# A change to a kernel

A Trainium2 kernel in Tile for eight cores. Each change is traced through the code before it is run; then its result is given, and at the end why.

## The inputs

From the reference program:

~~~python
D_MODEL = 1024
BATCH = 1
SEQ = 2048
DEPTH = 2
CTX_LEN = 256
GRID_W = 64
Q_BLOCK = 128
ROPE_THETA = 10000.0
EPS = 1e-6
A_HEAD_DIM = 128
A_HEADS = D_MODEL // (2 * A_HEAD_DIM)
A_KV_HEADS = A_HEADS // 2
A_WIDTH = A_HEADS * A_HEAD_DIM
A_KV_WIDTH = A_KV_HEADS * A_HEAD_DIM
B_HEAD_DIM = 64
B_HEADS = D_MODEL // (4 * B_HEAD_DIM)
B_QK_WIDTH = B_HEADS * 2 * B_HEAD_DIM
B_WIDTH = B_HEADS * 2 * B_HEAD_DIM
ATTN_WIDTH = A_WIDTH + B_WIDTH
KV_COLS = 2 * A_KV_WIDTH + B_QK_WIDTH + B_WIDTH
ATTN_IN_COLS = KV_COLS + A_WIDTH + B_QK_WIDTH + ATTN_WIDTH
F_GROUPS = 4
F_WIDTH = D_MODEL
F_GROUP_DIM = F_WIDTH // F_GROUPS
N_ATTN_LAYERS = (DEPTH + 1) // 2
N_FOURIER_LAYERS = DEPTH // 2
kernel_name = "hybrid_gqa_diffattn_fourier_dit"
_drawn_inputs = setup_float32
def setup_float32(seed: int = 0) -> dict:
    key = jax.random.key(0)
    ks = jax.random.split(key, 24)
    nrm = lambda k, shape: jax.random.normal(k, shape, dtype=jnp.float32)
    D = D_MODEL
    return {
        "x": nrm(ks[0], (BATCH, SEQ, D)),
        "c": nrm(ks[1], (BATCH, D)),
        "ctx": nrm(ks[2], (BATCH, CTX_LEN, D)),
        "c_ctx": nrm(ks[3], (D,)),
        "ada_w": nrm(ks[4], (DEPTH, D, 3 * D)) * (0.5 * D ** -0.5),
        "ada_b": nrm(ks[5], (DEPTH, 3 * D)) * 0.01,
        "norm_g": 1.0 + 0.02 * nrm(ks[6], (DEPTH, D)),
        "attn_in_w": nrm(ks[7], (N_ATTN_LAYERS, D, ATTN_IN_COLS)) * D ** -0.5,
        "attn_qn_g": 1.0 + 0.02 * nrm(ks[8], (N_ATTN_LAYERS, A_HEAD_DIM)),
        "attn_kn_g": 1.0 + 0.02 * nrm(ks[9], (N_ATTN_LAYERS, A_HEAD_DIM)),
        "lam_q1": 0.1 * nrm(ks[10], (N_ATTN_LAYERS, B_HEAD_DIM)),
        "lam_k1": 0.1 * nrm(ks[11], (N_ATTN_LAYERS, B_HEAD_DIM)),
        "lam_q2": 0.1 * nrm(ks[12], (N_ATTN_LAYERS, B_HEAD_DIM)),
        "lam_k2": 0.1 * nrm(ks[13], (N_ATTN_LAYERS, B_HEAD_DIM)),
        "attn_subln_g": 1.0 + 0.02 * nrm(ks[14], (N_ATTN_LAYERS, 2 * B_HEAD_DIM)),
        "attn_out_w": nrm(ks[15], (N_ATTN_LAYERS, ATTN_WIDTH, D)) * ATTN_WIDTH ** -0.5,
        "fourier_in_w": nrm(ks[16], (N_FOURIER_LAYERS, D, 2 * F_WIDTH)) * D ** -0.5,
        "fourier_out_w": nrm(ks[17], (N_FOURIER_LAYERS, F_WIDTH, D)) * F_WIDTH ** -0.5,
        "final_g": 1.0 + 0.02 * nrm(ks[18], (D,)),
    }
def setup_float32(seed=0):
    import zlib
    import numpy as np
    out = dict(_drawn_inputs(seed))
    spreads = {}
    factors = {'ctx': 4.33,
     'c_ctx': 2.81,
     'ada_b': 6.892,
     'norm_g': 8.0,
     'attn_qn_g': 8.0,
     'attn_kn_g': 8.0,
     'lam_q1': 64.0,
     'lam_k1': 4.906,
     'lam_q2': 64.0,
     'lam_k2': 43.656,
     'attn_subln_g': 31.72,
     'final_g': 8.408}
    for name, (base, spread) in spreads.items():
        noise = np.random.default_rng([zlib.crc32(name.encode()), seed]).standard_normal(out[name].shape)
        drawn = base * np.exp(spread * noise) if base else spread * noise
        out[name] = __import__('jax').numpy.asarray(drawn.astype(out[name].dtype))
    for name, factor in factors.items():
        out[name] = (out[name] * factor).astype(out[name].dtype)
    return out
def setup_inputs():
    return {k: jnp.asarray(v).astype(jnp.bfloat16) for k, v in setup_float32(0).items()}
~~~

## The kernel

This version passes the check below. Parts that the changes do not touch are left out, as marked.

~~~python
import ml_dtypes
import numpy as np
import concourse.bass as bass
import concourse.tile as tile
from concourse import mybir
from concourse.libnrt import get_dma_mask_from_physical, logical_to_physical_core_id
F32 = mybir.dt.float32
BF = mybir.dt.bfloat16
F16 = mybir.dt.float16
AF = mybir.ActivationFunctionType
OP = mybir.AluOpType
AX = mybir.AxisListType
ET = mybir.EngineType
N_CORES = 8
GROUPS = [list(range(8))]
D = 1024
SEQ = 2048
TOK = 256
EPS = 1e-6
ALL = ("core_a", "core_b", "hbm")
def input_shard_spec():
    return {
        "x": (None, ALL, None),
        "ctx": (None, ALL, None),
        "ada_w": (None, None, ALL),
        "ada_b": (None, ALL),
    }
def _rope_tables(dim):
    rows = np.repeat(np.arange(SEQ // 64, dtype=np.float32), 64)
    cols = np.tile(np.arange(64, dtype=np.float32), SEQ // 64)
    quarter = dim // 4
    inv = (10000.0 ** (-np.arange(quarter, dtype=np.float32) / quarter)).astype(np.float32)
    ang = np.stack([rows[:, None] * inv, cols[:, None] * inv], axis=1)
    c, s = np.cos(ang), np.sin(ang)
    C = np.stack([c, c], axis=2).reshape(SEQ, dim)
    S = np.stack([-s, s], axis=2).reshape(SEQ, dim)
    return C.astype(np.float32), S.astype(np.float32)
def _phys(logical):
    return int(logical_to_physical_core_id(logical, node_id_4=0, trn_type="TRN2"))
def _bf(a):
    return np.ascontiguousarray(a).astype(ml_dtypes.bfloat16)
def kernel(tc, ins, outs):
# ... lines 43 to 55 left out
    for r in range(4):
        th = 2 * np.pi * (np.outer(n_, 4 * kp + r) % 2048) / 2048
        tabs.append(np.stack([np.cos(th), -np.sin(th)], axis=1))
    dftn_t = nc.inline_tensor(_bf(np.stack(tabs, axis=1)), name="dftn_tab")
    eye_t = nc.inline_tensor(_bf(np.eye(128)), name="eye_tab")
# ... lines 61 to 65 left out
    with contextlib.ExitStack() as es:
        pers = es.enter_context(tc.sbuf_pool(name="pers", bufs=1))
        work = es.enter_context(tc.sbuf_pool(name="work", bufs=2))
        dram = es.enter_context(tc.tile_pool(name="dramp", bufs=1, space=bass.MemoryType.DRAM))
        def T(shape, dt, name, pool=pers):
            return pool.tile(shape, dt, name=name)
# ... lines 72 to 82 left out
        ctx_sb = work.tile([32, D], BF, name="ctx_sb", bufs=1)
# ... lines 84 to 91 left out
        def load_ada(l):
            ada_w[l] = wpool.tile([128, 8, 384], BF, name="ada_w", tag="ada_w")
            nc.sync.dma_start(out=ada_w[l][:], in_=ins["ada_w"][l].rearrange("(k p) c -> p k c", p=128))
# ... lines 95 to 103 left out
        def wblock(parts, w=None, k0=0, k1=8):
            if w is None:
                w = wpool.tile([128, 8, 512], BF, name="wblk", tag="wblk", bufs=5)
            o = 0
            for c0, n in parts:
                nc.sync.dma_start(
                    out=w[:, k0:k1, o : o + n],
                    in_=w_in[0, k0 * 128 : k1 * 128, c0 : c0 + n].rearrange("(k p) c -> p k c", p=128))
                o += n
            return w
        kvpool_cm = tc.sbuf_pool(name="kv", bufs=1, side="right")
        kvpool = kvpool_cm.__enter__()
        kT_all = kvpool.tile([128, 8, 6, 288], F16, name="kT_all")
        v_all = kvpool.tile([128, 8, 2, 6, 130], BF, name="v_all")
        vc_all = kvpool.tile([128, 2, 6, 130], BF, name="vc_all")
        kT_mine = wpool.tile([128, 6, 288], F16, name="kT_mine")
        v_mine = wpool.tile([128, 2, 6, 130], BF, name="v_mine")
        kcT = kvpool.tile([128, 6, 256], F16, name="kcT")
        vc_mine = wpool.tile([32, 6, 130], BF, name="vc_mine")
        vcD = dram.tile([256, 780], BF, name="vcD")
        qT = kvpool.tile([128, 8, 256], F16, name="qT")
# ... lines 125 to 129 left out
        def allgather(dst, src, pattern, stream):
            with tc.collective(replica_groups=GROUPS, shared_outs=[dst], sems=1, stream=stream) as cc:
                (s,) = cc.sems
                inc = cc.remote_dma_broadcast_einops(dst, src, remote_sem=s, repeat=pattern)
                cc.wait_inc(s, inc, acquire=[dst])
            return cc.last_trigger.ins
        def after_send(trigger):
            with tc.issue_after(trigger):
                return nc.gpsimd.memset(mark[:], 0.0).ins
        @contextlib.contextmanager
        def after(ins):
            traced = nc.cur_bb.bb.instructions
            n = len(traced)
            yield
            for i in traced[n:]:
                if "DMA" in type(i).__name__ and not "Remote" in type(i).__name__:
                    tc.add_manual_dep(
                        i, ins.name,
                        mybir.DependencyInfo(mybir.DependencyClass.Sync, mybir.DependencyReason.DATA))
        def alltoall(dst, src, stream):
            with tc.collective(replica_groups=GROUPS, shared_outs=[dst], sems=1, stream=stream) as cc:
                (s,) = cc.sems
                inc = cc.remote_dma_broadcast_einops(dst, src, remote_sem=s, rearrange="R p S f -> S p R f")
                cc.wait_inc(s, inc, acquire=[dst])
        def rstd_of(dst, ssq, p, n, scale):
            nc.gpsimd.tensor_scalar(dst, ssq, scale, EPS, op0=OP.mult, op1=OP.add)
            nc.gpsimd.tensor_tensor(dst, dst, mhalf[:p, :n], op=OP.pow)
        psS_cm = tc.psum_pool(name="psS", bufs=2)
        psS = psS_cm.__enter__()
        psA_cm = tc.psum_pool(name="psA", bufs=2)
        psA = psA_cm.__enter__()
        def big():
            return psA.tile([128, 512], F32, name="big", tag="big", bufs=4)
        def tp(dt=F16):
            return psA.tile([128, 8, 128], dt, name="tp", tag="tp", bufs=2)
        sc_t = T([128, 8, 2], F32, "sc_t")
        silc = T([128, 8, 2], F16, "silc")
        def silu_c():
            ps = psS.tile([128, 38], BF, name="rt", tag="S")
            nc.tensor.transpose(ps[:], rows[:], identb[0:38, 0:38])
            nc.vector.tensor_copy(cvt[:], ps[:])
            nc.scalar.activation(sc_t[:], cvec, AF.Tanh, scale=0.5)
            nc.vector.scalar_tensor_tensor(sc_t[:], sc_t[:], 1.0, cvec, op0=OP.add, op1=OP.mult)
            nc.vector.tensor_scalar(silc[:], sc_t[:], 0.5, None, op0=OP.mult)
        gateD = [dram.tile([1, D], F32, name=f"gateD{l}") for l in range(2)]
        modsC = [T([128, 8, 6], F32, f"modsC{l}") for l in range(2)]
        mods_mine = [T([128, 6], F32, f"mods_mine{l}") for l in range(2)]
        modv = [m[:].rearrange("p r (j s) -> p (r j) s", s=2) for m in modsC]
        def ada(l):
            ps = big()
            for j in range(3):
                for k in range(8):
                    nc.tensor.matmul(
                        ps[:, 2 * j : 2 * j + 2], ada_w[l][:, k, j * 128 : (j + 1) * 128], silc[:, k, :],
                        start=k == 0, stop=k == 7)
            nc.vector.tensor_tensor(
                mods_mine[l][:].rearrange("p (j s) -> p j s", s=2), ps[:, 0:6].rearrange("p (j s) -> p j s", s=2),
                ada_b[:, l, :].unsqueeze(2).to_broadcast([128, 3, 2]), op=OP.add)
            return allgather(modsC[l][:].rearrange("p r f -> p (r f)"), mods_mine[l][:], "R p f -> S p (R f)", f"ada{l}")
        hT = wpool.tile([128, 8, 288], F16, name="hT")
        ssx = T([128, 3], F32, "ssx")
        rsx = T([128, 3], F32, "rsx")
        xn = wpool.tile([128, 3, D], F16, name="xn", tag="xn")
        nc.vector.memset(hT[:, 0:2, :], 0.0)
        warm = psS.tile([128, 512], F32, name="warm", tag="S")
        def warm_up(n):
            for i in range(n):
                nc.tensor.matmul(
                    warm[:], hT[:, 0, 0:128], hT[:, 0:2, 0:256], start=True, stop=True)
        tabq = T([128, 2, 2, 128], F32, "tabq", wpool)
        tabk = T([128, 2, 2, 128], F32, "tabk", wpool)
        tabqb = T([128, 2, 2, 64], F32, "tabqb", wpool)
        tabkb = rope[:, :, 256:384].rearrange("p t (a b) -> p t a b", a=2)
        w_A = wblock([(0, 256)])
        rope_tabs = []
        with tc.manual_schedule(engines={ET.PE, ET.Activation, ET.DVE}):
            warm_up(10)
            silu_c()
            warm_up(3)
            sent = ada(0)
            warm_up(8)
        with after(after_send(sent)):
            w_kB = wblock([(512, 512)])
            nc.sync.dma_start(out=rope[:], in_=rope_t[bass.ds(pid * 256, 256), :].rearrange("(t p) c -> p t c", p=128))
            nc.sync.dma_start(out=gqk[:, 0], in_=ins["attn_qn_g"][0, :].partition_broadcast(128))
            nc.sync.dma_start(out=gqk[:, 1], in_=ins["attn_kn_g"][0, :].partition_broadcast(128))
            nc.sync.dma_start(out=w_A[:, :, 256:512], in_=w_in[0, :, 256:512].rearrange("(k p) c -> p k c", p=128))
            w_vB = wblock([(1024, 512)])
            subg = T([128, 128], BF, "subg")
            nc.sync.dma_start(out=subg[:], in_=ins["attn_subln_g"][0, :].partition_broadcast(128))
            lamv = T([128, 4, 64], BF, "lamv")
            for i, nm in enumerate(["lam_q1", "lam_k1", "lam_q2", "lam_k2"]):
                nc.sync.dma_start(out=lamv[:, i], in_=ins[nm][0, :].partition_broadcast(128))
            w_qB = wblock([(2048, 512)])
            w_qA = wblock([(1536, 512)])
        with tc.manual_schedule(engines={ET.PE, ET.Activation, ET.DVE}):
            for t in range(3):
                src, p = (x_sb[:, t], 128) if t < 2 else (ctx_sb[:], 32)
                junk = work.tile([128, D], BF, name="junkb", bufs=1)
                nc.scalar.activation(
                    junk[:p], src, AF.Square, scale=D ** -0.5, accum_out=ssx[:p, t : t + 1])
                rstd_of(rsx[:p, t : t + 1], ssx[:p, t : t + 1], p, 1, 1.0)
                nc.vector.tensor_scalar(xn[:p, t], src, rsx[:p, t : t + 1], None, op0=OP.mult)
            xT = [tp() for i in range(2)]
            for t in range(2):
                for k in range(8):
                    nc.tensor.transpose(
                        xT[k // 4].rearrange("p a b -> p (a b)")[:, (k % 4) * 256 + t * 128 : (k % 4) * 256 + (t + 1) * 128],
                        xn[:, t, k * 128 : (k + 1) * 128], ident16[:])
            cT = psS.tile([128, 8, 32], F16, name="cT", tag="S")
            for k in range(8):
                nc.tensor.transpose(cT[:, k], xn[:32, 2, k * 128 : (k + 1) * 128], ident16[:32, :32])
            def mod_cols(l):
                sc = T([128, 8, 2], F32, f"sc{l}")
                nc.vector.scalar_tensor_tensor(
                    sc[:], modv[l][:, 8:16], 1.0, ngc[:, l, :].unsqueeze(2).to_broadcast([128, 8, 2]),
                    op0=OP.add, op1=OP.mult)
                return modv[l][:, 0:8], sc
            sh0, sc0 = mod_cols(0)
            for k in (0, 4, 1, 5, 2, 6, 3, 7):
                src = xT[k // 4].rearrange("p a b -> p (a b)")[:, (k % 4) * 256 : (k % 4 + 1) * 256]
                a, b = sc0[:, k, 0:1], sh0[:, k, 0:1]
                if k < 4:
                    nc.vector.tensor_scalar(hT[:, k, 0:256], src, a, b, op0=OP.mult, op1=OP.add)
                else:
                    nc.scalar.activation(hT[:, k, 0:256], src, AF.Identity, bias=b, scale=a)
            mc = wpool.tile([128, 8, 32], F32, name="mc")
            nc.vector.tensor_tensor(mc[:], cT[:], sc0[:, :, 1:2].to_broadcast([128, 8, 32]), op=OP.mult)
            nc.vector.tensor_tensor(hT[:, :, 256:288], mc[:], sh0[:, :, 1:2].to_broadcast([128, 8, 32]), op=OP.add)
            def rope_tables():
                for tab, gi, sc in ((tabk, 1, 1.0), (tabq, 0, 128.0 ** -0.5)):
                    for t in range(2):
                        nc.vector.scalar_tensor_tensor(
                            tab[:, t, 0], rope[:, t, 0:128], sc, gqk[:, gi], op0=OP.mult, op1=OP.mult
                        )
                        o4 = tab[:, t, 1].rearrange("p (a h q) -> p a h q", a=2, h=2)
                        r4 = rope[:, t, 128:256].rearrange("p (a h q) -> p a h q", a=2, h=2)
                        g4 = gqk[:, gi].rearrange("p (a h q) -> p a h q", a=2, h=2)
                        for h in range(2):
                            nc.vector.scalar_tensor_tensor(
                                o4[:, :, h], r4[:, :, h], sc, g4[:, :, 1 - h], op0=OP.mult, op1=OP.mult
                            )
                for t in range(2):
                    nc.vector.tensor_scalar(
                        tabqb[:, t], rope[:, t, 256:384].rearrange("p (a b) -> p a b", a=2), 0.125, None, op0=OP.mult
                    )
            rope_tables()
        def proj(w, c0, n, t):
            p = 128 if t < 2 else 32
            ps = big()
            for k in range(8):
                nc.tensor.matmul(
                    ps[:p, 0:n], hT[:, k, t * 128 : t * 128 + p], w[:, k, c0 : c0 + n], start=k == 0, stop=k == 7)
            return ps
        NB = 4
        scr = wpool.tile([128, 3, 4, 128], F32, name="scr", tag="xn")
        def new_r16():
            return wpool.tile([128, 8, 128], F16, name="r16", tag="r16", bufs=5)
        def heads(ps, p, n):
            return ps[:p, 0 : n * 128].rearrange("p (h d) -> p h d", d=128)
        def part_B(r16, ps, p, t, tabB):
            pv = heads(ps, p, NB)
            t1 = scr[:, 0]
            t2 = scr[:, 1]
            nc.vector.tensor_tensor(
                t1.rearrange("p h (s d) -> p (h s) d", d=64),
                pv.rearrange("p h (s d) -> p (h s) d", d=64),
                tabB[:, t, 0].unsqueeze(1).to_broadcast([128, 2 * NB, 64]),
                op=OP.mult,
            )
            kb = pv.rearrange("p h (s a f q) -> p (h s) a f q", s=2, f=2, q=16)
            ob = t2.rearrange("p h (s a f q) -> p (h s) a f q", s=2, f=2, q=16)
            sb5 = tabB[:, t, 1].rearrange("p (a f q) -> p a f q", f=2, q=16)
            for f in range(2):
                nc.vector.tensor_tensor(
                    ob[:, :, :, f], kb[:, :, :, 1 - f],
                    sb5[:, :, f].unsqueeze(1).to_broadcast([128, 2 * NB, 2, 16]), op=OP.mult)
            nc.vector.tensor_tensor(r16[:, :NB], t1, t2, op=OP.add)
        def part_A(r16, ps, p, nA, t, tabA):
            pv = heads(ps, p, nA)
            kn = wpool.tile([128, 4, 128], F32, name="kn", tag="kn", bufs=2)
            ss = work.tile([128, 4], F32, name="ss")
            rs = work.tile([128, 4], F32, name="rs")
            junk = work.tile([128, 128], F32, name="junk2")
            for h in range(nA):
                nc.scalar.activation(junk[:p], pv[:, h], AF.Square, accum_out=ss[:p, h : h + 1])
            rstd_of(rs[:p, :nA], ss[:p, :nA], p, nA, 1.0 / 128)
            return lambda: part_A2(r16, pv, kn, rs, p, nA, t, tabA)
        def part_A2(r16, pv, kn, rs, p, nA, t, tabA):
            n = NB + nA
# ... lines 320 to 327 left out
            t2 = wpool.tile([128, 4, 128], F32, name="t2a", tag="t2a")
# ... lines 329 to 334 left out
            for f in range(2):
                nc.gpsimd.tensor_tensor(
                    o5[:, :, :, f], k5[:, :, :, 1 - f],
                    s5[:, :, f].unsqueeze(1).to_broadcast([128, nA, 2, 32]), op=OP.mult)
            nc.gpsimd.tensor_tensor(r16[:, NB:n], t1[:, :nA], t2[:, :nA], op=OP.add)
        def transpose_heads(r16, p, h0, h1, dst):
            ps = tp(F16)
            for h in range(h0, h1):
                nc.tensor.transpose(ps[:, h, :p], r16[:p, h], ident16[:p, :p])
            nc.scalar.copy(dst[:, h0:h1], ps[:, h0:h1, :p])
        with tc.manual_schedule(engines={ET.PE, ET.Activation, ET.DVE}):
            kr = [new_r16() for t in range(3)]
            P3 = (128, 128, 32)
            def kA_mm(t):
                return part_A(kr[t], proj(w_A, 0, 256, t), 128, 2, t, tabk)
            def kB_mm(t):
                part_B(kr[t], proj(w_kB, 0, 512, t), 128, t, tabkb)
            def k_T(t, h0, h1):
                transpose_heads(kr[t], P3[t], h0, h1, kT_mine[:, :, t * 128 : t * 128 + P3[t]])
            def v_mm(t):
                dst = v_mine[:, t]
                ps = proj(w_vB, 0, 512, t)
                nc.scalar.copy(dst[:, 0:4, 0:128], heads(ps, P3[t], 4))
                ps = proj(w_A, 256, 256, t)
                nc.vector.tensor_copy(dst[:, 4:6, 0:128], heads(ps, P3[t], 2))
            def ctx_mm():
                cols = [(w_A, 0, 256), (w_kB, 0, 512), (w_A, 256, 256), (w_vB, 0, 512)]
                ps = [big(), big()] + [psS.tile([128, 512], F32, name="cv", tag="S") for i in range(2)]
                for k in range(8):
                    for j, (w, c0, n) in enumerate(cols):
                        nc.tensor.matmul(
                            ps[j][32 * j : 32 * j + 32, 0:n], hT[:, k, 256:288], w[:, k, c0 : c0 + n],
                            start=k == 0, stop=k == 7)
                nc.vector.tensor_copy(kr[2][:32, 0:4], ps[1][32:64, 0:512].rearrange("p (h d) -> p h d", d=128))
                nc.scalar.copy(vc_mine[:, 0:4, 0:128], ps[3][96:128, 0:512].rearrange("p (h d) -> p h d", d=128))
                nc.scalar.copy(vc_mine[:, 4:6, 0:128], ps[2][64:96, 0:256].rearrange("p (h d) -> p h d", d=128))
                return part_A(kr[2], ps[0], 32, 2, 2, None)
            def mm8(ps, w, t, k0=0, k1=8):
                for k in range(k0, k1):
                    nc.tensor.matmul(
                        ps[:], hT[:, k, t * 128 : (t + 1) * 128], w[:, k, :], start=k == 0, stop=k == 7)
            qr = [new_r16() for t in range(2)]
            def qB_mm(t):
                ps = psS.tile([128, 512], F32, name="qB", tag="S")
                mm8(ps, w_qB, t)
                part_B(qr[t], ps, 128, t, tabqb)
            rot0 = kA_mm(0)
            rot1 = kA_mm(1)
            kB_mm(0)
            rot0()
            kB_mm(1)
            rot1()
            k_T(0, 0, 4)
            rot2 = ctx_mm()
            rot2()
            k_T(1, 0, 4)
            k_T(0, 4, 6)
            v_mm(0)
            k_T(2, 0, 6)
            k_T(1, 4, 6)
            v_mm(1)
            qB_mm(0)
            qB_mm(1)
        sent = allgather(kT_all[:].rearrange("p r h t -> p r (h t)"), kT_mine[:].rearrange("p h t -> p (h t)"),
                         "R p f -> S p R f", "k")
        w_g = [None, None]
        with after(after_send(sent)):
            w_g[0] = wblock([(2560, 512)])
        nc.vector.tensor_copy(kcT[:].rearrange("p h (r t) -> p h r t", r=8),
                              kT_all[:, :, :, 256:288].rearrange("p r h t -> p h r t"))
        sent = allgather(v_all[:].rearrange("p r t h d -> p r (t h d)"), v_mine[:].rearrange("p t h d -> p (t h d)"),
                         "R p f -> S p R f", "v")
        fing = T([128, D], BF, "fing")
        last_load = after_send(sent)
        with after(last_load):
            w_g[1] = wblock([(3072, 512)])
            load_ada(1)
            nc.sync.dma_start(out=fing[:], in_=ins["final_g"][:].partition_broadcast(128))
        allgather(vcD[:], vc_mine[:].rearrange("p h d -> p (h d)"), "R p f -> S (R p) f", "vc")
        sublnf = T([128, 128], F32, "sublnf")
        nc.vector.tensor_scalar(sublnf[:], subg[:], 0.5 * (1.0 - 0.2), None, op0=OP.mult)
        gB = [(False, h, (h, h)) for h in range(4)]
        gA = [(True, 4 + j, (4 + 2 * j, 5 + 2 * j)) for j in range(2)]
        groups = [gB[0], gA[0], gB[1], gA[1], gB[2], gB[3]]
        def q_op(g, u, cols):
            isA, kv, qh = g
            if isA:
                return qT[:, qh[u], cols]
            return qT[64 * u : 64 * u + 64, qh[u], cols]
        def k_rows(g, u):
            return slice(0, 128) if g[0] else slice(64 * u, 64 * u + 64)
        mx_of, mrow_of = {}, {}
        def s_chunk(gi, t, ch, between=None):
            g = groups[gi]
            n = 512 if ch < 4 else 256
            if (gi, t) not in mx_of:
                mx_of[gi, t] = work.tile([128, 2, 5], F32, name="mx", bufs=6)
            pss = [psS.tile([128, 512], F32, name="S", tag="S") for u in range(2)]
            for u in range(2):
                r = k_rows(g, u)
                lhs = q_op(g, u, slice(t * 128, (t + 1) * 128))
                if ch < 4:
                    rhs = kT_all[r, 2 * ch : 2 * ch + 2, g[1], 0:256]
                else:
                    rhs = kcT[r, g[1], :]
                nc.tensor.matmul(pss[u][:, :n], lhs, rhs, start=True, stop=True)
            for u in range(2):
                nc.vector.tensor_reduce(mx_of[gi, t][:, u, ch : ch + 1], pss[u][:, :n], axis=AX.X, op=OP.max)
                if between:
                    between()
        mm_of = {}
        def m_max(gi, t):
            mm_of[gi, t] = work.tile([128, 2], BF, name="mm", bufs=4)
            nc.vector.tensor_reduce(mm_of[gi, t][:], mx_of[gi, t][:], axis=AX.X, op=OP.max)
        def m_rows(gi, t):
            ps = psS.tile([128, 2, 128], F32, name="mps", tag="S")
            for u in range(2):
                nc.tensor.matmul(
                    ps[:, u], mm_of[gi, t][:, u : u + 1].to_broadcast([128, 128]), identb[:], start=True, stop=True)
            if gi not in mrow_of:
                mrow_of[gi] = work.tile([128, 512], BF, name="mrow", bufs=3)
            nc.vector.tensor_scalar(
                mrow_of[gi][:].rearrange("p (u t c) -> p u t c", u=2, t=2)[:, :, t], ps[:], -1.0, None, op0=OP.mult)
        LEAD = 18
        chunks = [(g, t, ch) for g in range(6) for t in range(2) for ch in range(5)]
        with after(last_load):
            nc.sync.dma_start(out=vc_all[:].rearrange("p t h d -> p t (h d)"),
                              in_=vcD[:].rearrange("(t p) f -> p t f", p=128))
        with tc.manual_schedule(engines={ET.PE, ET.Activation, ET.DVE}):
            qps = [None, None]
            gps = [None, None]
            qa2 = [None, None]
            def q_A(t, k0, k1):
                if k0 == 0:
                    qps[t] = big()
                mm8(qps[t], w_qA, t, k0, k1)
                if k1 == 8:
                    qa2[t] = part_A(qr[t], qps[t], 128, 4, t, tabq)
            def q_T(t, h0):
                transpose_heads(qr[t], 128, h0, h0 + 4, qT[:, :, t * 128 : (t + 1) * 128])
            def gate(t, half, k0, k1):
                cs = slice(512 * half, 512 * half + 512)
                if k0 == 0:
                    gps[t] = big()
                ps = gps[t]
                mm8(ps, w_g[half], t, k0, k1)
                if k1 == 8:
                    th = work.tile([128, 512], F32, name="junk")
                    nc.scalar.activation(th[:], ps[:], AF.Tanh, scale=0.5)
                    nc.scalar.copy(gs[:, t, cs], ps[:])
                    nc.gpsimd.tensor_tensor(th[:], th[:], gs[:, t, cs], op=OP.mult)
                    nc.gpsimd.tensor_tensor(gs[:, t, cs], gs[:, t, cs], th[:], op=OP.add)
                if half == 1 and k1 == 8:
                    gB_ = gs[:, t, 512:1024].rearrange("p (h d) -> p h d", d=128)
                    nc.gpsimd.tensor_tensor(
                        gB_, gB_, sublnf[:].unsqueeze(1).to_broadcast([128, 4, 128]), op=OP.mult)
            q_T(0, 0)
            fill = [lambda k=k: q_A(0, k, k + 2) for k in (0, 2, 4, 6)]
            fill += [lambda k=k: q_A(1, k, k + 2) for k in (0, 2, 4, 6)]
            fill[4] = lambda: (q_T(1, 0), q_A(1, 0, 2))
            fill[5] = lambda: (qa2[0](), q_A(1, 2, 4))
            for h in range(2):
                fill += [lambda t=t, h=h, k=k: gate(t, h, k, k + 2) for t in range(2) for k in (0, 2, 4, 6)]
            fill.insert(13, lambda: qa2[1]())
            fill.insert(19, lambda: q_T(0, 4))
            fill.insert(26, lambda: q_T(1, 4))
            def between():
                if fill:
                    fill.pop(0)()
            for c in chunks[:LEAD]:
                s_chunk(*c, between=between)
                if c[2] == 4:
                    m_max(c[0], c[1])
                    m_rows(c[0], c[1])
            while fill:
                between()
            ada(1)
        lam2 = T([128, 2], F32, "lam2")
        lamj = T([128, 64], F32, "lamj")
        neglam = T([128, 1], F32, "neglam")
        for i in range(2):
            nc.vector.tensor_tensor_reduce(
                lamj[:], lamv[:, 2 * i], lamv[:, 2 * i + 1], 1.0, 0.0, OP.mult, OP.add, lam2[:, i : i + 1]
            )
        nc.scalar.activation(lam2[:], lam2[:], AF.Exp)
        nc.vector.scalar_tensor_tensor(neglam[:], lam2[:, 1:2], -0.2, lam2[:, 0:1], op0=OP.add, op1=OP.subtract)
        psA_cm.__exit__(None, None, None)
        wpool_cm.__exit__(None, None, None)
        w2_cm = tc.sbuf_pool(name="w2", bufs=1, reuse_waits="tile")
        w2 = w2_cm.__enter__()
        psB_cm = tc.psum_pool(name="psB", bufs=1, reuse_waits="tile")
        psB = psB_cm.__enter__()
        def k_tile(g, u, pr, i):
            r = k_rows(g, u)
            if pr < 8:
                return kT_all[r, pr, g[1], i * 128 : (i + 1) * 128]
            return kcT[r, g[1], i * 128 : (i + 1) * 128]
        def v_tile(g, pr, i):
            if pr < 8:
                return v_all[:, pr, i, g[1], 0:129]
            return vc_all[:, i, g[1], 0:129]
        st_of = {}
        def sel_round(gi, pr):
            g = groups[gi]
            mr = mrow_of[gi]
            ps = [psB.tile([128, 512], F32, name=f"ST{b}", tag=f"ST{b}", bufs=2) for b in range(2)]
            st_of[gi, pr] = ps
            for b in range(2):
                r = slice(64 * b, 64 * b + 64)
                rhs = mr[r, :] if g[0] else mr[r, b * 256 : (b + 1) * 256].unsqueeze(1).to_broadcast([64, 2, 256])
                nc.tensor.matmul(ps[b][:], selB[r], rhs, start=True, stop=False)
        def st_round(gi, pr):
            g = groups[gi]
            ps = st_of.pop((gi, pr))
            if g[0]:
                for i in range(2):
                    nc.tensor.matmul(
                        ps[i][:], k_tile(g, 0, pr, i), qT[:, g[2][0] : g[2][0] + 2, :].rearrange("p h t -> p (h t)"),
                        start=False, stop=True)
            else:
                for i in range(2):
                    for u in range(2):
                        nc.tensor.matmul(
                            ps[u][:, i * 256 : (i + 1) * 256], k_tile(g, u, pr, i), q_op(g, u, slice(0, 256)),
                            start=False, stop=i == 1)
            pt = [work.tile([128, 512], BF, name=f"PT{b}", bufs=4) for b in range(2)]
            for b in range(2):
                nc.scalar.activation(pt[b][:], ps[b][:], AF.Exp)
            return pt
        def pv_round(gi, pr, pt, U):
            g = groups[gi]
            for a in range(2):
                for b in range(2):
                    i, u = (a, b) if g[0] else (b, a)
                    for t in range(2):
                        nc.tensor.matmul(
                            U[u][:, t * 129 : (t + 1) * 129],
                            pt[a][:, b * 256 + t * 128 : b * 256 + (t + 1) * 128],
                            v_tile(g, pr, i),
                            start=pr == 0 and i == 0 and t == 0,
                            stop=pr == 8 and i == 1 and t == 1,
                        )
        def fold_gate(eng, w, l, k):
            return eng.tensor_tensor(w[:, k], w[:, k], gbc[:, l], op=OP.mult).ins
        def og_transpose(t, k0, k1, ps=None):
            if ps is None:
                ps = psS.tile([128, 8, 128], BF, name="ogp", tag="S")
            for k in range(k0, k1):
                nc.tensor.transpose(ps[:, k], og[:, t, k * 128 : (k + 1) * 128], identb[:])
            dst, src = ogT[:, k0:k1, t * 128 : (t + 1) * 128], ps[:, k0:k1]
            if t == 0:
                nc.vector.tensor_copy(dst, src)
            else:
                nc.scalar.copy(dst, src)
        def post_last(gi, U):
            c = 512 + groups[gi][1] * 128
            uv = [U[u][:, 0:258].rearrange("p (t c) -> p t c", t=2) for u in range(2)]
            rl = [work.tile([128, 2], F32, name=f"rl{u}") for u in range(2)]
            o = work.tile([128, 2, 128], F32, name="ob")
            sq = work.tile([128, 2, 128], F32, name="obsq")
            vs = work.tile([128, 2], F32, name="obv")
            for u in range(2):
                nc.vector.reciprocal(rl[u][:], uv[u][:, :, 128])
            for t in range(2):
                nc.scalar.activation(o[:, t], uv[0][:, t, 0:128], AF.Copy, scale=rl[0][:, t : t + 1])
            nc.vector.tensor_scalar(rl[1][:], rl[1][:], neglam[:, 0:1], None, op0=OP.mult)
            for t in range(2):
                nc.vector.scalar_tensor_tensor(
                    o[:, t], uv[1][:, t, 0:128], rl[1][:, t : t + 1], o[:, t], op0=OP.mult, op1=OP.add)
                nc.scalar.activation(
                    sq[:, t], o[:, t], AF.Square, scale=128.0 ** -0.5, accum_out=vs[:, t : t + 1])
            nc.vector.tensor_scalar(vs[:], vs[:], EPS, None, op0=OP.add)
            nc.gpsimd.tensor_tensor(vs[:], vs[:], mhalf[:, 0:2], op=OP.pow)
            for t in range(2):
                nc.vector.scalar_tensor_tensor(
                    og[:, t, c : c + 128], o[:, t], vs[:, t : t + 1], gs[:, t, c : c + 128], op0=OP.mult, op1=OP.mult)
        def post(gi, U):
            g = groups[gi]
            us = work.tile([128, 2, 258], F32, name="us")
# ... lines 614 to 616 left out
            rl = work.tile([128, 2, 2], F32, name="rl")
# ... lines 618 to 626 left out
            else:
                c = 512 + g[1] * 128
                nc.gpsimd.tensor_scalar(rl[:, 1], rl[:, 1], neglam[:, 0:1], None, op0=OP.mult)
                o = work.tile([128, 2, 128], F32, name="ob")
                sq = work.tile([128, 2, 128], F32, name="obsq")
                vs = work.tile([128, 2], F32, name="obv")
                for t in range(2):
                    nc.gpsimd.tensor_scalar(o[:, t], uv[:, 0, t, 0:128], rl[:, 0, t : t + 1], None, op0=OP.mult)
                    nc.gpsimd.tensor_scalar(
                        uv[:, 1, t, 0:128], uv[:, 1, t, 0:128], rl[:, 1, t : t + 1], None, op0=OP.mult)
                    nc.gpsimd.tensor_tensor(o[:, t], o[:, t], uv[:, 1, t, 0:128], op=OP.add)
                def rest():
                    for t in range(2):
                        nc.scalar.activation(sq[:, t], o[:, t], AF.Square, accum_out=vs[:, t : t + 1])
                    rstd_of(vs[:], vs[:], 128, 2, 1.0 / 128)
                    for t in range(2):
                        nc.gpsimd.tensor_scalar(o[:, t], o[:, t], vs[:, t : t + 1], None, op0=OP.mult)
                        nc.gpsimd.tensor_tensor(og[:, t, c : c + 128], o[:, t], gs[:, t, c : c + 128], op=OP.mult)
                later.append(rest)
        later = []
        rowq = []
        rounds = [(g, pr) for g in range(6) for pr in range(9)]
        todo = list(chunks[LEAD:])
        pts, U_of = {}, {}
        with tc.manual_schedule(engines={ET.PE, ET.Activation, ET.DVE, ET.Pool}):
            def s_next():
                c = todo.pop(0)
                s_chunk(*c)
                if c[2] == 4:
                    m_max(c[0], c[1])
                    rowq.append(c[:2])
            def pv(i):
                gi, pr = rounds[i]
                if pr == 0:
                    U_of[gi] = [psB.tile([128, 512], F32, name=f"U{u}", tag=f"U{u}") for u in range(2)]
                pv_round(gi, pr, pts.pop(i), U_of[gi])
                if i == 0:
                    with after(nc.cur_bb.bb.instructions[-1]):
                        load_second()
                if 14 <= i < 46 and i % 4 == 2:
                    fold_gate(nc.gpsimd, wo, 0, (i - 14) // 4)
                if pr == 4 and later:
                    later.pop()()
                if gi == 5 and pr in (6, 7):
                    og_transpose(pr - 6, 0, 7)
                if pr == 8:
                    (post if gi < 4 else post_last)(gi, U_of[gi])
            wo = w2.tile([128, 8, D], BF, name="wo", tag="wo")
            wfi = w2.tile([128, 8, 2 * D], BF, name="wfi", tag="wfi")
            gbc = w2.tile([128, 2, D], F32, name="gbc")
            tabn = w2.tile([128, 4, 4, 2, 512], BF, name="tabn")
            dgt = w2.tile([128, 2, 512], BF, name="dgt")
            def load_second():
                nc.sync.dma_start(out=wo[:], in_=w_out[0].rearrange("(k p) c -> p k c", p=128))
                for l in range(2):
                    nc.sync.dma_start(out=gateD[l][0, :].rearrange("(k p) -> p k", p=128), in_=modv[l][:, 16:24, 0])
                    nc.sync.dma_start(out=gbc[:, l], in_=gateD[l][0, :].partition_broadcast(128))
                nc.sync.dma_start(out=wfi[:], in_=wf_in[0].rearrange("(k p) c -> p k c", p=128))
                nc.sync.dma_start(out=dgt[:], in_=dftg_t[:].rearrange("(k p) c -> p k c", p=128))
                nc.sync.dma_start(out=tabn[:], in_=dftn_t[:].rearrange("(i p) r a k -> p i r a k", p=128))
            for b in range(28):
# ... lines 688 to 702 left out
                if 0 < b:
                    if not crosses:
                        pv(i - 2)
                    pv(i - 1)
                while rowq:
                    m_rows(*rowq.pop(0))
        psB_cm.__exit__(None, None, None)
        psS_cm.__exit__(None, None, None)
# ... lines 711 to 713 left out
        def L(shape, dt, name, tag=None):
            return l1.tile(shape, dt, name=name, tag=tag or name)
# ... lines 716 to 719 left out
        def cbig():
            return psC.tile([128, 512], F32, name="cbig", tag="cbig", bufs=6)
        def ctp():
            return psT.tile([128, 8, 128], BF, name="ctp", tag="ctp", bufs=2)
        def pair():
            return [cbig(), cbig()]
        def mean_square(ps, ss, rs):
            for c in range(2):
                junk = work.tile([128, 512], F32, name="junk")
                nc.scalar.activation(
                    junk[:], ps[c][:], AF.Square, scale=D ** -0.5, accum_out=ss[:, c : c + 1])
            nc.vector.scalar_tensor_tensor(rs, ss[:, 0:1], EPS, ss[:, 1:2], op0=OP.add, op1=OP.add)
            return nc.gpsimd.tensor_tensor(rs, rs, mhalf[:, 0:1], op=OP.pow).ins
        x1h = L([128, 2, D], BF, "x1h")
# ... lines 734 to 741 left out
        def norm(t, ps):
            powered.append(mean_square(ps, ss1[:, t, 0:2], ss1[:, t, 2:3]))
            rs = ss1[:, t, 2:3]
            nc.vector.tensor_scalar(xn1[:, t, 0:512], ps[0][:], rs, None, op0=OP.mult)
            nc.scalar.activation(xn1[:, t, 512:1024], ps[1][:], AF.Copy, scale=rs)
        def mod(t):
            pt = [ctp(), ctp()]
            for k in range(8):
                nc.tensor.transpose(pt[k // 4][:, k % 4], xn1[:, t, k * 128 : (k + 1) * 128], identb[:])
            for k in (0, 4, 1, 5, 2, 6, 3, 7):
                a, b = sc1[:, k, 0:1], sh1[:, k, 0:1]
                dst, src = h1T[t][:, k], pt[k // 4][:, k % 4]
                if k < 4:
                    nc.vector.tensor_scalar(dst, src, a, b, op0=OP.mult, op1=OP.add)
                else:
                    nc.scalar.activation(dst, src, AF.Identity, bias=b, scale=a)
        def keep_x1(t):
            nc.scalar.copy(x1h[:, t, 0:512], cb[t][0][:])
            nc.vector.tensor_copy(x1h[:, t, 512:1024], cb[t][1][:])
        def u_mm(t):
            ps = pair()
            for ct in range(8):
                for k in range(8):
                    nc.tensor.matmul(
                        ps[ct // 4][:, (ct % 4) * 128 : (ct % 4 + 1) * 128], wfi[:, k, ct * 128 : (ct + 1) * 128], h1T[t][:, k],
                        start=k == 0, stop=k == 7)
            return ps
        def u_out(t, ps):
            nc.scalar.copy(uT[t][:, 0:4].rearrange("p c t -> p (c t)"), ps[0][:])
            nc.vector.tensor_copy(uT[t][:, 4:8].rearrange("p c t -> p (c t)"), ps[1][:])
# ... lines 772 to 789 left out
        def g_proj(q):
# ... lines 791 to 799 left out
            th = work.tile([128, 512], F32, name="junk")
            nc.scalar.activation(th[:], ps[:], AF.Tanh, scale=0.5)
            nc.vector.scalar_tensor_tensor(
                gT[:, q * 2 : q * 2 + 2, :].rearrange("p c t -> p (c t)"), th[:], 1.0, ps[:],
                op0=OP.add, op1=OP.mult)
        def radix4(t, eng):
            X = abr[t][:].rearrange("p (m i) (a c) -> p m i a c", m=4, a=2)
            e_, o_, d_, f_ = (L([128, 2, 2, 128], BF, f"{nm}{t}", tag=f"{nm}_") for nm in "eodf")
            z = zr[t]
            eng.tensor_tensor(d_[:], X[:, 0], X[:, 2], op=OP.subtract)
            eng.tensor_tensor(f_[:], X[:, 1], X[:, 3], op=OP.subtract)
            nc.vector.tensor_tensor(e_[:], X[:, 0], X[:, 2], op=OP.add)
            nc.vector.tensor_tensor(o_[:], X[:, 1], X[:, 3], op=OP.add)
            nc.vector.tensor_tensor(z[:, 0], e_[:], o_[:], op=OP.add)
            nc.vector.tensor_tensor(z[:, 2], e_[:], o_[:], op=OP.subtract)
            nc.vector.tensor_tensor(z[:, 1, :, 0], d_[:, :, 0], f_[:, :, 1], op=OP.subtract)
            nc.vector.tensor_tensor(z[:, 1, :, 1], d_[:, :, 1], f_[:, :, 0], op=OP.add)
            nc.vector.tensor_tensor(z[:, 3, :, 0], d_[:, :, 0], f_[:, :, 1], op=OP.add)
            nc.vector.tensor_tensor(z[:, 3, :, 1], d_[:, :, 1], f_[:, :, 0], op=OP.subtract)
        fs = [L([128, 8, 32, 4], BF, f"fs{t}") for t in range(2)]
        fg = [L([128, 8, 128], BF, f"fg{t}") for t in range(2)]
        ns = {}
        def dft_n(t, tt):
            if t not in ns:
                ns[t] = pair()
            ps = ns[t]
            for r in (0, 2, 1, 3):
                for i in range(2):
                    for a in range(2):
                        nc.tensor.matmul(
                            ps[r // 2][:, (r % 2) * 256 : (r % 2 + 1) * 256], zr[tt][:, r, i, a],
                            tabn[:, 2 * i + tt, r, a, t * 256 : (t + 1) * 256],
                            start=tt == 0 and r % 2 == 0 and i == 0 and a == 0,
                            stop=tt == 1 and r % 2 == 1 and i == 1 and a == 1)
        def dft_out(t):
            for r in (0, 2):
                dst = fs[t][:].rearrange("p d j r -> p r (d j)")[:, r : r + 2]
                src = ns[t][r // 2][:].rearrange("p (r c) -> p r c", r=2)
                if r == 0:
                    nc.scalar.mul(dst, src, 0.5 / SEQ ** 0.5)
                else:
                    nc.vector.tensor_scalar(dst, src, 0.5 / SEQ ** 0.5, None, op0=OP.mult)
            alltoall(fr[t][:], fs[t][:].rearrange("p d j r -> p d (j r)"), f"f{t}")
        def gate_f(t, h):
            ks = slice(4 * h, 4 * h + 4)
            nc.vector.tensor_tensor(fg[t][:, ks], fr[t][:, ks], gT[:, ks, t * 128 : (t + 1) * 128], op=OP.mult)
        with tc.manual_schedule(engines={ET.PE, ET.Activation, ET.DVE}):
            cb = [pair() for t in range(2)]
            def cb_mm(t, c, k0, k1):
                cs = slice(c * 512, (c + 1) * 512)
                if k0 == 0:
                    nc.tensor.matmul(cb[t][c][:], identb[:], x_sb[:, t, cs], start=True, stop=False)
                for k in range(k0, k1):
                    nc.tensor.matmul(
                        cb[t][c][:], ogT[:, k, t * 128 : (t + 1) * 128], wo[:, k, cs], start=False, stop=k == 7)
# ... lines 855 to 862 left out
            wfo = w2.tile([128, 8, D], BF, name="wfo", tag="wo")
# ... lines 864 to 868 left out
            for k in range(4):
                f = fold_gate(nc.gpsimd, wfo, 1, k)
                tc.add_manual_dep(f, powered[1].name, mybir.DependencyInfo(
# ... lines 872 to 903 left out
        oE = w2.tile([128, 2, 2, 8, 512], BF, name="oE", tag="wfi")
        ov = out[0].rearrange("(r t p) (c d) -> t c p r d", t=2, p=128, c=2)
        with tc.collective(replica_groups=GROUPS, shared_outs=[oE[:]], sems=4, stream="o") as cc:
            cbo = []
            with tc.manual_schedule(engines={ET.PE, ET.Activation, ET.DVE}):
                for t in range(2):
                    cbo.append(pair())
                    for c in range(2):
                        cs = slice(c * 512, (c + 1) * 512)
# ... lines 913 to 927 left out
            for t in range(2):
                for c in range(2):
                    cs = slice(c * 512, (c + 1) * 512)
                    for arm in tc.SwitchCoreId(engines=[ET.Pool, ET.SP], n=128):
                        me = arm.logical % 8
                        root = _phys(arm.logical - me)
# ... lines 934 to 953 left out
~~~

## The check

Each version is built for the chip and then run in the instruction-level simulator with its race detector on. The run must end, and the outputs must be finite and agree with the reference within bounds. A version can fail by a data race, a semaphore race, a deadlock, NaN or inf, wrong values, a read of memory that it has not written, or a refusal by the build. The simulator fills memory that was never written with NaN and refuses most reads of bytes that still belong to an earlier tile. Tile gives a tile its slot at its first write; tiles of one tag take their slots in the order in which the code first writes them, while other ready work may be reordered; a deadlock over slots is found when the kernel is built. The race detector takes semaphore waits and drains, with what follows from them, as order. Queue order serves between TensorE's matmuls and transposes, except in the row-tile case below; on another engine it does not order a compute instruction's write after an earlier compute instruction's read, whatever the distance. It also counts as data races, when nothing orders them, two engines on one PSUM bank and 32-partition quadrant, reads included; two matmuls from different row tiles of one tiling mode into one bank and quadrant; and two Pool instructions in which different Q7 cores both read or both write the same 16 partitions, the cores being counted from each operand's start partition. A wait on an engine's compute instruction covers its earlier compute instructions. Most reads of SBUF or PSUM bytes last written under another tensor's name are refused, padding included.

## Change 1, to the kernel above

~~~diff
--- before.py
+++ after.py
@@ -222,7 +222,7 @@
                 nc.sync.dma_start(out=lamv[:, i], in_=ins[nm][0, :].partition_broadcast(128))
             w_qB = wblock([(2048, 512)])
             w_qA = wblock([(1536, 512)])
-        with tc.manual_schedule(engines={ET.PE, ET.Activation, ET.DVE}):
+        with tc.manual_schedule(engines={ET.PE, ET.Activation, ET.DVE, ET.Pool}):
             for t in range(3):
                 src, p = (x_sb[:, t], 128) if t < 2 else (ctx_sb[:], 32)
                 junk = work.tile([128, D], BF, name="junkb", bufs=1)
@@ -412,7 +412,9 @@
             nc.sync.dma_start(out=fing[:], in_=ins["final_g"][:].partition_broadcast(128))
         allgather(vcD[:], vc_mine[:].rearrange("p h d -> p (h d)"), "R p f -> S (R p) f", "vc")
         sublnf = T([128, 128], F32, "sublnf")
-        nc.vector.tensor_scalar(sublnf[:], subg[:], 0.5 * (1.0 - 0.2), None, op0=OP.mult)
+        lam2 = T([128, 2], F32, "lam2")
+        lamj = T([128, 64], F32, "lamj")
+        neglam = T([128, 1], F32, "neglam")
         gB = [(False, h, (h, h)) for h in range(4)]
         gA = [(True, 4 + j, (4 + 2 * j, 5 + 2 * j)) for j in range(2)]
         groups = [gB[0], gA[0], gB[1], gA[1], gB[2], gB[3]]
@@ -489,17 +491,30 @@
                     nc.gpsimd.tensor_tensor(
                         gB_, gB_, sublnf[:].unsqueeze(1).to_broadcast([128, 4, 128]), op=OP.mult)
             q_T(0, 0)
+            nc.vector.tensor_scalar(sublnf[:], subg[:], 0.5 * (1.0 - 0.2), None, op0=OP.mult)
+            for i in range(2):
+                nc.vector.tensor_tensor_reduce(
+                    lamj[:], lamv[:, 2 * i], lamv[:, 2 * i + 1], 1.0, 0.0, OP.mult, OP.add, lam2[:, i : i + 1]
+                )
+            nc.scalar.activation(lam2[:], lam2[:], AF.Exp)
+            nc.vector.scalar_tensor_tensor(neglam[:], lam2[:, 1:2], -0.2, lam2[:, 0:1], op0=OP.add, op1=OP.subtract)
             fill = [lambda k=k: q_A(0, k, k + 2) for k in (0, 2, 4, 6)]
             fill += [lambda k=k: q_A(1, k, k + 2) for k in (0, 2, 4, 6)]
             fill[4] = lambda: (q_T(1, 0), q_A(1, 0, 2))
             fill[5] = lambda: (qa2[0](), q_A(1, 2, 4))
             for h in range(2):
                 fill += [lambda t=t, h=h, k=k: gate(t, h, k, k + 2) for t in range(2) for k in (0, 2, 4, 6)]
-            fill.insert(13, lambda: qa2[1]())
-            fill.insert(19, lambda: q_T(0, 4))
-            fill.insert(26, lambda: q_T(1, 4))
+            fill.insert(10, lambda: qa2[1]())
+            fill.insert(15, lambda: q_T(0, 4))
+            fill.insert(22, lambda: q_T(1, 4))
+            for f in fill[:4]:
+                f()
+            del fill[:4]
+            n_fill = len(fill)
+            calls = []
             def between():
-                if fill:
+                calls.append(0)
+                while n_fill - len(fill) < n_fill * len(calls) // (2 * LEAD):
                     fill.pop(0)()
             for c in chunks[:LEAD]:
                 s_chunk(*c, between=between)
@@ -507,17 +522,8 @@
                     m_max(c[0], c[1])
                     m_rows(c[0], c[1])
             while fill:
-                between()
+                fill.pop(0)()
             ada(1)
-        lam2 = T([128, 2], F32, "lam2")
-        lamj = T([128, 64], F32, "lamj")
-        neglam = T([128, 1], F32, "neglam")
-        for i in range(2):
-            nc.vector.tensor_tensor_reduce(
-                lamj[:], lamv[:, 2 * i], lamv[:, 2 * i + 1], 1.0, 0.0, OP.mult, OP.add, lam2[:, i : i + 1]
-            )
-        nc.scalar.activation(lam2[:], lam2[:], AF.Exp)
-        nc.vector.scalar_tensor_tensor(neglam[:], lam2[:, 1:2], -0.2, lam2[:, 0:1], op0=OP.add, op1=OP.subtract)
         psA_cm.__exit__(None, None, None)
         wpool_cm.__exit__(None, None, None)
         w2_cm = tc.sbuf_pool(name="w2", bufs=1, reuse_waits="tile")
~~~

### Trace

1. The hunks, in order.
 - Hunk 1 adds `ET.Pool` to the manual schedule of the norm block. It touches the order of the Pool ops there, the three `rstd_of` pairs on `rsx`.
 - Hunk 2 takes away the early write of `sublnf` and puts the tiles `lam2` [128,2], `lamj` [128,64] and `neglam` [128,1] (F32, pool `pers`) there.
 - Hunk 3 writes `sublnf`, `lam2`, `lamj` and `neglam` inside the scheduled block after `q_T(0, 0)`. It moves the inserts from 13/19/26 to 10/15/22, runs `fill[:4]` at once, and paces the rest with `n_fill` and `calls`. This touches `big` (4 banks), `tp` (2), `qT`, `qr`, `gs`, and the tags `kn`, `t2a`, `junk`.
 - Hunk 4 drains `fill` directly and removes the old lambda block before `psA_cm.__exit__`.

2. Hunk 1: can ordering Pool close a cycle? The Pool ops in the block are `nc.gpsimd.tensor_scalar(dst, ssq, ...)` and the `pow` that follows, for t = 0, 1, 2. Each waits for `accum_out=ssx[:p, t : t + 1]` of the Square with the same t, which ACT issues in the same order. The first op of trip t = 2 on Pool needs only Square 2. No Square needs an `rsx`. Earlier Pool work includes the ada(0) exchange and `after_send`'s memset, and neither reads `rsx` or `xn`. If the Pool queue held these ops until the exchange ended, every core would still have sent its `mods_mine` first, because `ada(0)` needs only `silc` and its weights. No cycle arises.

3. Do the Pool pairs clash between Q7 cores? All operands start at partition 0 (`rsx[:p]`, `ssx[:p]`, `mhalf[:p, :n]`), so core k serves partitions 16k..16k+15 in every one of them. The Trainium skill's GPSIMD page asks for a semaphore wait only where another core wrote the partitions read. That does not occur here.

4. Hunk 2: who writes the moved tiles before their first read? `sublnf` is read only in `gate` under `half == 1 and k1 == 8`, which is traced after the new write following `q_T(0, 0)`. `subg` and `lamv` are filled by sync DMAs traced long before, each under its own name. `lam2[:, i : i + 1]` is written for i = 0 and 1, so both columns exist before the Exp reads them. `neglam` is written before its printed reader in `post`. `lamj` is written twice by DVE and read by nobody; both writes go to one tracked tile.

5. Are the moved operands legal and free of cycles? `tensor_tensor_reduce` takes two bf16 SBUF inputs that both start at partition 0, so the hang rule for different start quadrants has no case. Exp runs in SBUF on ACT. DVE now waits for `lamv` in its fixed order, but those loads precede `w_qB` and `w_qA` on sync and wait for the ada(0) send mark. They do not depend on any later DVE work. The arithmetic is the same as before, and the tiles stay in `pers`, so the close of `wpool` does not free them.

6. Building `fill`. The 24 base entries are q_A(0) at 0-3, q_A(1) at 4-7, gate(0,0) at 8-11, gate(1,0) at 12-15, gate(0,1) at 16-19 and gate(1,1) at 20-23.
 - After insert 10: qa2[1] at 10, the rest of gate(0,0) at 11-12, gate(1,0) from 13.
 - After insert 15: q_T(0,4) at 15, the rest of gate(1,0) at 16-17, gate(0,1) at 18-21.
 - After insert 22: q_T(1,4) at 22, gate(1,1) at 23-26.
 There are 27 entries. Four run at once and are deleted, so `n_fill` = 23. Both qa2 closures exist when called: `qa2[0]` is set by q_A(0,6,8) in the immediate four, and `qa2[1]` by index 7, before index 10.

7. Pacing. After call c, floor(23c/36) entries have run. `s_chunk` issues its matmuls first and then makes two calls, so 2m calls have come before chunk m. Does any S matmul read `qT` before it is written?
 - Group 0, t = 0 (chunk 0): heads 0 and t 0 come from `q_T(0, 0)` ahead of the loop. Closed.
 - Group 0, t = 1 (chunk 5): q_T(1,0) is in the first remaining entry, run at c = 2 (46/36 = 1). Ten calls precede chunk 5. Closed.
 - Group 1, t = 0 (chunk 10): q_T(0,4) is remaining entry 12 (index 15 - 4 = 11). It needs 23c/36 >= 12, so c = 19; 20 calls precede the chunk. Closed with one call to spare.
 - Group 1, t = 1 (chunk 15): q_T(1,4) is entry 19 (22 - 4 = 18). It needs c >= 29.7, so c = 30. Exactly 30 calls precede chunk 15, and floor(690/36) = 19. It runs in the second call of chunk 14. Closed with nothing to spare.
 - Last call, c = 36: 23 of 23, so `pop(0)` never meets an empty list and the closing `while fill` does nothing.

8. Do the late transposes read finished `qr`? q_T(0,4) at 15 follows `qa2[0]()` at 5, and q_T(1,4) at 22 follows `qa2[1]()` at 10. part_A2's printed last line writes `r16[:, NB:n]`, heads 4-7, on Pool. Tile orders the PE read after it. The rest of part_A2 is left out in part.

9. Slots of `big`, bufs=4. First writes in order: qps[0], qps[1], gps for gate(0,0), gate(1,0), gate(0,1), gate(1,1), then ada(1). The fifth needs the slot of qps[0], whose last printed user is qa2[0] at index 5; the fifth starts at index 18. The sixth, at 23, needs qps[1], whose reader qa2[1] is at 10. The seventh needs gate(0,0), whose Tanh and copy come at index 12. Every release is traced before the new first write, so PE does not wait on work queued behind itself. `gps[0]` is replaced at 18, after its last use at 12.

10. Other tags. `kn` (2 bufs) and `t2a` (1) are taken first by qa2[0], then by qa2[1]. `ss` and `rs` have two slots for the two q calls, and qa2[1] comes before any third. `tp` has two slots, and each is copied by ACT within its own `transpose_heads`. Fills do not use tag `S`, so the two `pss` held across `between` meet no third claimant; `m_rows` follows both reductions. PSUM bank sharing is unchanged, since each tile still has its own bank.

11. Hunk 4: what went with the removed block? It held no semaphore or explicit wait. The `psA` and `wpool` exits follow `ada(1)` directly, and `reuse_waits="tile"` attaches waits to the tiles there. None of the moved tiles lies in those pools. In Python, the loop name `f` is rebound later by `f = fold_gate(...)`, and the fill lambdas take k, t and h as defaults, so the values hold.

12. Weighing. No unordered access, missing writer, slot cycle or altered number was found. The riskiest new access is the S matmul of chunk 15 reading `qT` heads 4 and 5 at t = 1. It is closed by `while n_fill - len(fill) < n_fill * len(calls) // (2 * LEAD)`, which gives 19 at call 30, just before that chunk. What stays open is part_A2's left-out lines. The forecast is a pass.

Verdict before the run: it passes the check (chance of passing: 88 in 100).

### Result

The version passed the check.

## Why change 1 passed

A near version read memory that it had not written, or went out of bounds:

~~~text
concourse.bass_interp.WorkerFailure: Worker process crashed during simulation: 2 (exit code 1), 3 (exit code 1), 4 (exit code 1), 5 (exit code 1), 6 (exit code 1), 7 (exit code 1), 8 (exit code 1)
Worker 2 raised RuntimeError: Attempt to read data for sbuf tensor qT_147 (id: 25) accessed memory that's uninitialized
(The other workers' errors are in this exception's `raised`, and on stderr.)
~~~

From that version to this one:

~~~diff
--- before.py
+++ after.py
@@ -505,7 +505,7 @@
             for h in range(2):
                 fill += [lambda t=t, h=h, k=k: gate(t, h, k, k + 2) for t in range(2) for k in (0, 2, 4, 6)]
-            fill.insert(13, lambda: qa2[1]())
-            fill.insert(19, lambda: q_T(0, 4))
-            fill.insert(26, lambda: q_T(1, 4))
+            fill.insert(10, lambda: qa2[1]())
+            fill.insert(15, lambda: q_T(0, 4))
+            fill.insert(22, lambda: q_T(1, 4))
             for f in fill[:4]:
                 f()
~~~

The easiest place to break was an S matmul reading `qT` heads 4 and 5 before `q_T(0, 4)` or `q_T(1, 4)` had been issued. `s_chunk` issues its matmuls before its two `between` calls, so 2m calls precede chunk m, and `n_fill * len(calls) // (2 * LEAD)` is 23c // 36 entries after c calls.

In the passing version `q_T(0, 4)` is remaining entry 12. It runs at call 19, and chunk 10 follows 20 calls. `q_T(1, 4)` is entry 19. It runs at call 30, the last one before chunk 15.

The near version has the inserts at 13, 19 and 26 and differs only in those lines. There `q_T(0, 4)` is entry 16 and needs call 26, while chunk 10 has seen 20 calls and 12 entries. `q_T(1, 4)` is entry 23 and needs call 36, against 30. Its message says `qT_147` was uninitialized. The reader is likely the matmul of chunk 10, as the message does not name it.

The same inserts were safe before the change because each call popped one entry: `q_T(0, 4)` was the 20th of 20 calls, and `q_T(1, 4)` the 27th of 30. The rule comes from the code and the check's statement: a read traced before the write gets unwritten bytes.

On a chip. No chip run of this version is shown, and a pass in the simulator leaves that open.

The trace in hindsight. The forecast was right. Step 7 decided it, and its counts recompute: entry 12 at call 19, entry 19 at call 30.

Step 2 is false in "`ada(0)` needs only `silc` and its weights": it also reads `ada_b[:, l, :]`. The conclusion stands, since that too has no `rsx`. Step 4 is false in "its printed reader in `post`": `post_last` also reads `neglam`, later than the write.

Steps 8 to 10 leaned on `part_A2`, partly left out; the pass settles those doubts for the simulator only.

To carry over. When the pace of interleaved filler work changes from one entry per call, recount for each consumer that the entry writing its operand runs within the calls before it, because insert positions tuned to the old pace can fall too late.
